# A change to a kernel

A Trainium2 kernel in raw Bass. Each change is traced through the code before it is run; then its result is given, and at the end why.

## The inputs

From the reference program:

~~~python
D_MODEL = 1024
BATCH = 1
SEQ = 1024
DEPTH = 1
GRID_W = 64
CTX_LEN = 256
D_RNN = D_MODEL
LRU_BLOCKS = 8
LRU_BLOCK_W = D_RNN // LRU_BLOCKS
LRU_CONV_W = 4
LRU_CONV_LEFT = 2
LRU_C = 8.0
NA_HEADS = 16
HEAD_DIM = 64
D_ATT = NA_HEADS * HEAD_DIM
NA_ROWS = 8
NA_COLS = 16
ROPE_BASE = 10000.0
D_FF = ((8 * D_MODEL // 3 + 127) // 128) * 128
FFN_CONV_W = 3
FFN_CONV_LEFT = 1
N_MOD = 6
EPS = 1e-6
NEG_INF = -1e30
IN_SPLITS = (D_RNN, D_RNN + D_ATT, D_RNN + 2 * D_ATT, 2 * D_RNN + 2 * D_ATT, 2 * D_RNN + 3 * D_ATT, 2 * D_RNN + 3 * D_ATT + D_MODEL)
IN_COLS = 2 * D_RNN + 3 * D_ATT + 2 * D_MODEL
CTX_KV_COLS = D_RNN + 2 * D_ATT
kernel_name = 'hybrid_rglru_natten_dit_block'
_drawn_inputs = setup_inputs
def setup_inputs(seed: int = 0) -> dict:
    key = jax.random.key(seed)
    ks = jax.random.split(key, 32)
    L = DEPTH
    def nrm(k, shape, scale):
        return jax.random.normal(k, shape, jnp.float32) * scale
    a0 = jax.random.uniform(ks[15], (L, 2, D_RNN), jnp.float32, 0.9, 0.999)
    return {
        'x': nrm(ks[0], (BATCH, SEQ, D_MODEL), 1.0),
        'c': nrm(ks[1], (BATCH, D_MODEL), 1.0),
        'ctx': nrm(ks[2], (BATCH, CTX_LEN, D_MODEL), 1.0),
        'c_ctx': nrm(ks[3], (D_MODEL,), 1.0),
        'w_mod': nrm(ks[4], (L, D_MODEL, N_MOD * D_MODEL), 0.5 * D_MODEL ** -0.5),
        'b_mod': nrm(ks[5], (L, N_MOD * D_MODEL), 0.02),
        'norm_mix_g': 1.0 + nrm(ks[6], (L, D_MODEL), 0.02),
        'norm_ffn_g': 1.0 + nrm(ks[7], (L, D_MODEL), 0.02),
        'w_in': nrm(ks[8], (L, D_MODEL, IN_COLS), D_MODEL ** -0.5),
        'lru_conv_w': nrm(ks[9], (L, LRU_CONV_W, D_RNN), LRU_CONV_W ** -0.5),
        'lru_conv_b': nrm(ks[10], (L, D_RNN), 0.02),
        'lru_wa': nrm(ks[11], (L, 2, LRU_BLOCKS, LRU_BLOCK_W, LRU_BLOCK_W), LRU_BLOCK_W ** -0.5),
        'lru_ba': nrm(ks[12], (L, 2, D_RNN), 0.02),
        'lru_wx': nrm(ks[13], (L, 2, LRU_BLOCKS, LRU_BLOCK_W, LRU_BLOCK_W), LRU_BLOCK_W ** -0.5),
        'lru_bx': nrm(ks[14], (L, 2, D_RNN), 0.02),
        'lru_lambda': jnp.log(a0) - jnp.log1p(-a0),
        'q_norm_g': 1.0 + nrm(ks[16], (L, HEAD_DIM), 0.02),
        'k_norm_g': 1.0 + nrm(ks[17], (L, HEAD_DIM), 0.02),
        'na_rpb': nrm(ks[18], (L, NA_HEADS, 2 * NA_ROWS - 1, 2 * NA_COLS - 1), 0.1),
        'w_rnn_out': nrm(ks[19], (L, D_RNN, D_MODEL), D_RNN ** -0.5),
        'w_na_out': nrm(ks[20], (L, D_ATT, D_MODEL), D_ATT ** -0.5),
        'w_out': nrm(ks[21], (L, D_MODEL, D_MODEL), D_MODEL ** -0.5),
        'w_up': nrm(ks[22], (L, D_MODEL, 2 * D_FF), D_MODEL ** -0.5),
        'ffn_conv_w': nrm(ks[23], (L, FFN_CONV_W, 2 * D_FF), FFN_CONV_W ** -0.5),
        'ffn_conv_b': nrm(ks[24], (L, 2 * D_FF), 0.02),
        'w_down': nrm(ks[25], (L, D_FF, D_MODEL), D_FF ** -0.5),
    }
def setup_inputs(seed=0):
    import zlib
    import numpy as np
    out = dict(_drawn_inputs(seed))
    spreads = {}
    factors = {'ctx': 4.167,
     'norm_mix_g': 8.0,
     'norm_ffn_g': 8.0,
     'lru_conv_b': 5.432,
     'lru_ba': 8.0,
     'lru_bx': 8.0,
     'q_norm_g': 8.0,
     'k_norm_g': 8.0,
     'na_rpb': 39.143,
     'ffn_conv_b': 8.0}
    for name, (base, spread) in spreads.items():
        noise = np.random.default_rng([zlib.crc32(name.encode()), seed]).standard_normal(out[name].shape)
        drawn = base * np.exp(spread * noise) if base else spread * noise
        out[name] = __import__('jax').numpy.asarray(drawn.astype(out[name].dtype))
    for name, factor in factors.items():
        out[name] = (out[name] * factor).astype(out[name].dtype)
    return out
~~~

## The kernel

This version passes the check below. Parts that the changes do not touch are left out, as marked.

~~~python
from contextlib import ExitStack
import numpy as np
import concourse.bass as bass
from concourse import mybir
F32 = mybir.dt.float32
F32R = mybir.dt.float32r
ALU = mybir.AluOpType
ACT = mybir.ActivationFunctionType
AX_X = mybir.AxisListType.X
P = 128
D = 1024
KC = D // P
T = 1024
C = 256
N = C + T
GW = 64
HD = 64
PAIRS = KC
NT = T // P
NCT = C // P
# ... lines 21 to 28 left out
HALF = 512
assert sum(GROUPS) == FC
KEY_ROW0 = [min(max(2 * t - WIN // 2, 0), 2 * NT - WIN) for t in range(NT)]
KEY_ROWS = [9 if 2 <= t <= 5 else 8 for t in range(NT)]
BIAS_ROW0 = [KEY_ROW0[t] - 2 * t + WIN - 1 for t in range(NT)]
BIAS_ROWS = 14
def three_passes(pe, out, w_hi, w_lo, x_hi, x_lo, chunks):
    last = None
# ... lines 37 to 39 left out
        last = pe.matmul(out, w_lo(k), x_hi(k), start=False, stop=(k == chunks - 1))
    return last
def build(nc, xT, ctxT, svec, w_mod, b_mod, gains, w_fm, w_qkv, lru_w, lru_p, qk_g, rpb,
          w_mix, w_ff, ffn_p, consts, outT, yr_d, yn_d, smr_d, smn_d, bias_d):
    with ExitStack() as top:
        def sem(name):
            return top.enter_context(nc.semaphore(name))
        def sbuf(stack, name, shape, dt=F32):
            return stack.enter_context(nc.sbuf_tensor(name, shape, dt))
        def psum(stack, name, shape):
            return stack.enter_context(nc.psum_tensor(name, shape, F32))
# ... lines 51 to 92 left out
        root = sem("a_root")
        scaled = sem("a_scaled")
        hi_done = sem("a_hi")
        dve_step = sem("a_dve_step")
# ... lines 97 to 167 left out
                def then(ins):
                    steps[0] += 1
                    ins.then_inc(dve_step, 1)
                    dve.wait_ge(dve_step, steps[0])
# ... lines 172 to 221 left out
XR, Q0, Q1, Q2, G, MR, MN = range(7)
# ... lines 223 to 226 left out
Q_TILES = NT + NCT
ATT = 2 * NT
def mixer_block(nc, sem, sbuf, psum, w_fm, w_qkv, lru_w, qk_g, bias_d, consts,
                eps, lrup, decay, xnh, xnl, yr_d, yn_d, smr_d, smn_d):
    with ExitStack() as st:
# ... lines 232 to 236 left out
        bias = sbuf(st, "bias", [P, 2, BIAS_ROWS + 2, GW])
        cst = sbuf(st, "cst", [P, P + 3 * GW + 2 * NT * HD])
        gqk = sbuf(st, "gqk", [P, 2, HD])
# ... lines 240 to 242 left out
        lw = sbuf(st, "lw", [P, 4, P])
        lp = sbuf(st, "lp", [P, 15])
        stat = sbuf(st, "stat", [P, ATT, 7])
        ysc = sbuf(st, "ysc", [P, ATT, 2])
        ytmp = sbuf(st, "ytmp", [P, 2, HD])
        zero = sbuf(st, "zero", [P, 3])
        one = sbuf(st, "one", [P, 1])
        ytok = sbuf(st, "ytok", [P, 4, P])
# ... lines 251 to 256 left out
        with ExitStack() as rnn:
# ... lines 258 to 260 left out
            xc = sbuf(rnn, "xc", [P, N])
            h0 = sbuf(rnn, "h0", [P, N])
            gD = sbuf(rnn, "gD", [P, N])
            gR = sbuf(rnn, "gR", [P, N])
            gI = sbuf(rnn, "gI", [P, N])
            gA = sbuf(rnn, "gA", [P, N])
            gel = sbuf(rnn, "gel", [P, T])
        att = st.enter_context(ExitStack())
        qpS = sbuf(att, "qpS", [P, 2, T], F32R)
        qrS = sbuf(att, "qrS", [P, 2, T], F32R)
        kS = sbuf(att, "kS", [P, 2, T], F32R)
        kX = sbuf(att, "kX", [P, 2, T], F32R)
        kcS = sbuf(att, "kcS", [P, 2, C], F32R)
        kcX = sbuf(att, "kcX", [P, 2, C], F32R)
        vS = sbuf(att, "vS", [P, Q_TILES, 2, P], F32R)
        with ExitStack() as rot:
            qrot = sbuf(rot, "qrot", [P, T])
# ... lines 278 to 284 stand in the diff
        o_ps = [psum(st, f"o_ps{b}", [P, HALF]) for b in range(2)]
        tr_banks = t_ps + o_ps
        raw_in = [sem(f"b_raw_in{s}") for s in range(3)]
        w_hi = sem("b_w_hi")
        w_lo = sem("b_w_lo")
        f_full = sem("b_f_full")
# ... lines 291 to 300 left out
        dve_step = sem("b_dve_step")
        rms_root = sem("b_rms_root")
        yr_ready = sem("b_yr_ready")
        yr_out = sem("b_yr_out")
# ... lines 305 to 318 stand in the diff
        set_done = sem("b_set_done")
        qk_done = sem("b_qk_done")
        bound_done = sem("b_bound_done")
        exp_done = sem("b_exp_done")
        pt_full = sem("b_pt_full")
        pt_hi = sem("b_pt_hi")
        pt_lo = sem("b_pt_lo")
        pv_done = sem("b_pv_done")
        y_step = sem("b_y_step")
        y_done = sem("b_y_done")
        yt_full = sem("b_yt_full")
# ... lines 330 to 337 left out
            return (fh[:, s, :, :].rearrange("p k c -> p (k c)"), fl[:, s, :, :].rearrange("p k c -> p (k c)"))
        values = qkv[:, :, 2 * P:3 * P].rearrange("p t (h f) -> p t h f", f=HD)
        def raw_wait(eng, u, i):
# ... lines 341 to 347 stand in the diff
            def _(sp):
                sp.dma_start(cst[:, :], consts).then_inc(const_in, 16)
                sp.dma_start(gqk[:, :, :], bass.AP(tensor=qk_g.tensor, offset=0, ap=[[0, P], [HD, 2], [1, HD]]))\
                  .then_inc(const_in, 16)
                def load(u, i):
                    if u in (Q0, Q1, Q2):
                        src = w_qkv[bass.ds(i, 1), :, 1024 * (u - Q0):1024 * (u - Q0) + 1024]
                    else:
                        src = w_fm[bass.ds(i * 4 + (u - 3 if u else 0), 1), :, :]
# ... lines 357 to 362 left out
                def store(dst, i, half, src, done):
                    rows = dst[bass.ds(i, 1), :, :] if half is None else \
                        dst[bass.ds(i, 1), :, HALF * half:HALF * half + HALF]
                    sp.dma_start(rows.rearrange("a p t -> (a p) t"), src).then_inc(done, 16)
                def turn(i, first, last):
                    if not first:
                        sp.wait_ge(bound_done, i * ATT)
# ... lines 370 to 372 left out
                    if not first:
                        sp.wait_ge(f_full, i * F_USES)
# ... lines 375 to 409 left out
            def _(pool):
                pool.memset(ssq[:, :, :], 1.0).then_inc(set_done, 1)
                pool.memset(zero[:, :], 0.0).then_inc(set_done, 1)
                pool.memset(one[:, :], 1.0).then_inc(set_done, 1)
                pool.wait_ge(set_done, 3)
                pool.wait_ge(const_in, 32)
                def turn(i, first):
                    if not first:
                        pool.wait_ge(qk_done, i * ATT)
# ... lines 419 to 430 left out
                    pool.wait_ge(bias_done, i * 3 + 3)
                    copies = 0
                    for n, (src, t0, tiles) in enumerate(TR_JOBS):
# ... lines 434 to 451 stand in the diff
                def f_bank(i, j):
                    if j >= 2:
                        pe.wait_ge(f_free, i * F_USES + j - 1)
                    return f_ps[j % 2]
                def fm(i, j, u, slot, c0, c1):
                    bank = f_bank(i, j)
                    return three_passes(pe, bank[:, 0:c1 - c0], lambda k: fh[:, slot, k, :],
                                        lambda k: fl[:, slot, k, :], lambda k: xnh[:, k, c0:c1],
                                        lambda k: xnl[:, k, c0:c1], KC).then_inc(f_full, 1)
# ... lines 461 to 464 left out
                def q_tile(i, t):
                    c0 = C + P * t if t < NT else P * (t - NT)
                    w0 = 0 if t < NT else P
                    if t >= 2:
                        pe.wait_ge(q_free, i * Q_TILES + t - 1)
                    last = three_passes(pe, q_ps[t % 2][:, w0:384], lambda k: xnh[:, k, c0:c0 + P],
# ... lines 471 to 496 stand in the diff
                            src = (qkv[:, t, 0:P] if dst is qpS else qkv[:, NT + t, P:2 * P] if dst is kcS
                                   else (qrot if dst is qrS else krot)[:, P * t:P * t + P])
                            last = pe.transpose(tr_banks[n % 4][:, P * (t - t0):P * (t - t0) + P], src, ident)
                        last.then_inc(tr_full, 1)
                def scores(i, u):
                    t, h = u // 2, u % 2
                    a, b = (f_ps if u % 2 == 0 else q_ps)
                    if u >= 2:
                        pe.wait_ge(exp_done, i * ATT + u - 1)
                    r0 = KEY_ROW0[t]
                    inner = KEY_ROWS[t] == 9
# ... lines 508 to 511 left out
                    if inner:
                        for part, k in enumerate((kS, kX)):
                            rows = k[:, h, :].rearrange("p (r c) -> p r c", c=GW)[:, r0:r0 + 9:8, :]
                            pe.matmul(b[:, 0:P], q, rows, start=(part == 0), stop=(part == 1))
                    for part, k in enumerate((kcS, kcX)):
                        last = pe.matmul(b[:, P:P + C], qpS[:, h, P * t:P * t + P], k[:, h, :],
# ... lines 518 to 524 stand in the diff
                    for b in range(4):
                        last = pe.transpose(t_ps[0][:, P * b:P * b + P], p[:, P * b:P * b + P], ident)
                    last.then_inc(pt_full, 1)
                    if u >= 1:
                        pe.wait_ge(pt_lo, i * (2 * ATT) + 2 * u)
# ... lines 530 to 535 left out
                def weighted_values(i, u):
                    t, h = u // 2, u % 2
                    out = o_ps[u % 2][:, 0:P]
                    pe.wait_ge(pt_lo, i * (2 * ATT) + 2 * u + 2)
                    if u == 0:
                        pe.wait_ge(v_lo, i + 1)
                    if u >= 2:
                        pe.wait_ge(y_done, i * ATT + u - 1)
# ... lines 544 to 553 left out
                    last.then_inc(pv_done, 1)
                def y_transposes(i, j):
                    pe.wait_ge(y_done, i * ATT + (8 * j + 8))
                    for b in range(4):
                        last = pe.transpose(o_ps[1][:, P * b:P * b + P], ytok[:, b, :], ident)
                    last.then_inc(yt_full, 1)
                def turn(i, first):
                    pe.wait_ge(w_lo, i * UNITS + XR + 1)
                    fm(i, 0, XR, 0, *SEGS[0])
                    if not first:
                        y_transposes(i - 1, 1)
# ... lines 565 to 598 stand in the diff
                            weighted_values(i, u - 1)
                    weighted_values(i, ATT - 1)
                    pe.wait_ge(exp_done, i * ATT + ATT)
# ... lines 602 to 607 left out
            def _(act):
                def split_hi(u, i):
                    raw_wait(act, u, i)
                    act.copy(hi_parts(u)[0], raw[:, RAW_SLOT[u], :]).then_inc(w_hi, 1)
                def f_evac(i, j, out, func, **kw):
                    act.wait_ge(f_full, i * F_USES + j + 1)
                    return act.activation(out, f_ps[j % 2][:, 0:out.shape[1]], func, **kw).then_inc(f_free, 1)
                def q_evac(i, t):
                    w0 = 0 if t < NT else P
                    act.wait_ge(q_full, i * Q_TILES + t + 1)
                    act.copy(qkv[:, t, w0:384], q_ps[t % 2][:, w0:384])
# ... lines 619 to 631 stand in the diff
                       .then_inc(decayed, 1)
                    act.activation(gR[:, :], gR[:, :], ACT.Tanh, scale=lp[:, 13 + d:14 + d])
                    act.wait_ge(decayed, 4 * i + 2 * d + 1)
                    act.activation(gD[:, :], gA[:, :], ACT.Square).then_inc(decayed, 1)
                def root(i, d):
                    act.wait_ge(one_minus, 2 * i + d + 1)
                    act.activation(gD[:, :], gD[:, :], ACT.Sqrt).then_inc(rooted, 1)
                def tr_high(i, jobs):
                    for n in jobs:
                        dst, t0, tiles = TR_JOBS[n]
                        if dst is kcS:
                            act.wait_ge(yr_ready, i + 1)
                        act.wait_ge(tr_full, i * len(TR_JOBS) + n + 1)
                        for h, rows in enumerate(HEAD_ROWS):
# ... lines 646 to 651 stand in the diff
                def soft(i, u):
# ... lines 653 to 661 stand in the diff
                    act.wait_ge(pt_full, i * (2 * ATT) + 2 * u + 1)
                    if u >= 2:
                        act.wait_ge(pv_done, i * ATT + u - 1)
                    act.copy(probT[0][u % 2][:, 0:4, :], t_ps[0][:, :].rearrange("p (a b) -> p a b", b=P))\
                       .then_inc(pt_hi, 1)
                    act.wait_ge(pt_full, i * (2 * ATT) + 2 * u + 2)
                    if KEY_ROWS[u // 2] == 9:
                        act.copy(probT[0][u % 2][0:GW, 4, :], t_ps[1][0:GW, 0:P])
                    act.copy(probT[0][u % 2][:, 5:7, :], t_ps[1][:, P:3 * P].rearrange("p (a b) -> p a b", b=P))\
                       .then_inc(pt_hi, 1)
                def y_evac(i, j):
                    act.wait_ge(yt_full, i * 2 + (j + 1))
                    if not (isinstance(i, int) and i == 0 and j == 0):
                        act.wait_ge(yt_out, i * 32 + j * 16)
                    act.copy(yT[:, :], o_ps[1][:, :]).then_inc(yt_ready, 1)
                def branch_gate(i, first, j):
                    if j or not first:
                        act.wait_ge(stage_out, i * 64 + j * 16)
                    f_evac(i, 17 + j, stage[:, :], ACT.Sigmoid)
                act.wait_ge(set_done, 3)
                split_hi(XR, 0)
                def turn(i, first, last):
                    if not first:
                        act.wait_ge(qk_done, i * ATT)
                    for u in (Q0, Q1, Q2):
                        split_hi(u, i)
                    f_evac(i, 0, pad[:, 2:2 + C], ACT.Copy)
                    if not first:
# ... lines 690 to 726 stand in the diff
                    for u in range(ATT):
                        probT_high(i, u)
                        if u + 2 < ATT:
# ... lines 730 to 738 left out
            def _(dve):
                def split_lo(u, i):
                    raw_wait(dve, u, i)
                    dve.wait_ge(w_hi, i * UNITS + u + 1)
                    hi, lo = hi_parts(u)
                    dve.tensor_tensor(lo, raw[:, RAW_SLOT[u], :], hi.bitcast(F32), ALU.subtract).then_inc(w_lo, 1)
                steps = [0]
                def then(ins):
                    steps[0] += 1
                    ins.then_inc(dve_step, 1)
                    dve.wait_ge(dve_step, base[0] + steps[0])
                base = [0]
# ... lines 751 to 769 left out
                def head_squares(i, t):
                    g0 = 0 if t < NT else 2
                    dve.wait_ge(q_free, i * Q_TILES + t + 1)
                    dve.tensor_reduce(ssq[:, t, g0:4], sqs[:, t % 2, HD * g0:256].rearrange("p (g f) -> p g f", f=HD),
                                      AX_X, ALU.add).then_inc(sq_used, 1)
                def gated_input(i, d):
                    dve.wait_ge(f_free, i * F_USES + 9 + 6 * d)
                    then(dve.tensor_tensor(gI[:, :], gI[:, :], xc[:, :], ALU.mult))
                def complement(i, d):
                    dve.wait_ge(decayed, 4 * i + 2 * d + 2)
                    dve.scalar_tensor_tensor(gD[:, :], gD[:, :], 1.0, gR[:, :], ALU.add, ALU.mult)\
                       .then_inc(one_minus, 1)
                def scan(i, d):
                    dve.wait_ge(rooted, 2 * i + d + 1)
                    then(dve.tensor_tensor(gI[:, :], gI[:, :], gD[:, :], ALU.mult))
                    if d == 0:
                        dve.tensor_tensor_scan(h0[:, :], gA[:, :], gI[:, :], 0.0, ALU.mult, ALU.add)\
                           .then_inc(gates_free, 1)
                    else:
                        then(dve.tensor_tensor_scan(gI[:, C - 1::-1], gA[:, C - 1::-1], gI[:, C - 1::-1], 0.0,
                                                    ALU.mult, ALU.add))
                        then(dve.tensor_tensor_scan(gI[:, N - 1:C - 1:-1], gA[:, N - 1:C - 1:-1],
                                                    gI[:, N - 1:C - 1:-1], gI[:, 0:1], ALU.mult, ALU.add))
                        last = dve.tensor_tensor(h0[:, C:N], h0[:, C:N], gI[:, C:N], ALU.add)
                        then(last)
                def rnn_out(i):
                    dve.wait_ge(f_free, i * F_USES + 17)
                    dve.tensor_tensor(gel[:, :], gel[:, :], h0[:, C:N], ALU.mult).then_inc(yr_ready, 1)
                def head_norm(i, col, tiles, g):
                    x = qkv[:, 0:tiles, P * col:P * col + P].rearrange("p t (h f) -> p t h f", f=HD)
# ... lines 800 to 811 stand in the diff
                    x = qkv[:, 0:NT, P * col:P * col + P].rearrange("p t (h f) -> p t h f", f=HD)
                    dve.tensor_tensor(o4, x, cosT.unsqueeze(2).broadcast_to([P, NT, 2, HD]), ALU.mult)
                    for h in range(2):
# ... lines 815 to 820 left out
                    dve.tensor_tensor(out, out, swp[:, :], ALU.add).then_inc(done, 1)
                def tr_low(i, jobs):
                    for n in jobs:
                        dst, t0, tiles = TR_JOBS[n]
                        cols = slice(P * t0, P * (t0 + tiles))
                        dve.wait_ge(tr_hi, i * len(TR_JOBS) + n + 1)
                        for h, rows in enumerate(HEAD_ROWS):
                            last = dve.tensor_tensor(dst[HEAD_ROWS[1 - h], h, cols],
                                                     tr_banks[n % 4][rows, 0:P * tiles],
                                                     dst[rows, h, cols].bitcast(F32), ALU.subtract)
                        last.then_inc(tr_lo, 1)
                def v_low(i):
# ... lines 833 to 844 stand in the diff
                        out=p[:, inner:8, :], in0=a[:, 0:HALF - GW * inner].rearrange("p (r c) -> p r c", c=GW),
                        in1=bias[:, h, e:e + 8 - inner, :], scale=1.0, scalar=-3.0e38, op0=ALU.add, op1=ALU.max,
                        accum_out=stat[:, u, 1:2])
                    if inner:
                        last = dve.tensor_tensor_reduce(
# ... lines 850 to 884 stand in the diff
                def turn(i, first, last):
                    base[0] = 1 + i * STEPS
                    steps[0] = 0
# ... lines 888 to 909 stand in the diff
                    dve.tensor_scalar(v, v, -0.5 / HD, -0.5 * EPS, ALU.mult, ALU.add)
# ... lines 911 to 945 stand in the diff
        wh = sbuf(st, "wh_c", [P, 2, KC, P], F32R)
        wl = sbuf(st, "wl_c", [P, 2, KC, P], F32R)
# ... lines 948 to 958 left out
        part = sem("c_part")
# ... lines 960 to 962 left out
        with nc.Block() as block:
# ... lines 964 to 973 left out
            def _(pool):
# ... lines 975 to 980 left out
                for n in range(2, units):
                    src = (smr_d, smn_d, xT)[n // KC]
                    pool.wait_ge(free, 2 * n - 2)
                    pool.dma_start(aux[:, n % 2, :], src[n % KC]).then_inc(aux_in[n % 2], 16)
# ... lines 985 to 1102 left out
        squared, sq_used, root, rstd_done = sem("d_squared"), sem("d_sq_used"), sem("d_root"), sem("d_rstd")
# ... lines 1104 to 1283 left out
    col = np.arange(GW)
# ... lines 1285 to 1300 left out
    tiles = lambda a: a.reshape(NT, P, HD).transpose(1, 0, 2).reshape(P, NT * HD)
# ... lines 1302 to 1308 left out
    cols = lambda v: v.reshape(-1, P).T
    blocks = lambda w: w.reshape(w.shape[0] // P, P, w.shape[1] // P, P).transpose(2, 1, 0, 3)
    w_in = a["w_in"][0].reshape(KC, P, 7, KC, P)
    fm = w_in[:, :, [0, 3, 5, 6]].transpose(3, 2, 1, 0, 4).reshape(4 * KC, P, D)
# ... lines 1313 to 1350 left out
~~~

## The check

Each version is built for the chip and then run in the instruction-level simulator with its race detector on. The run must end, and the outputs must be finite and agree with the reference within bounds. A version can fail by a data race, a semaphore race, a deadlock, NaN or inf, wrong values, a read of memory that it has not written, or a refusal by the build. The simulator fills memory that was never written with NaN and refuses most reads of bytes that still belong to an earlier tile.

## Change 1, to the kernel above

~~~diff
--- before.py
+++ after.py
@@ -278,7 +278,7 @@
             krot = sbuf(rot, "krot", [P, T])
             swp = sbuf(rot, "swp", [P, T])
         probT = [[sbuf(att, f"probT{part}{n}", [P, 7, P], F32R) for n in range(2)] for part in "HL"]
-        prob = [sbuf(att, f"prob{n}", [P, 13, GW]) for n in range(2)]
+        prob = [sbuf(att, f"prob{n}", [P, 13, GW]) for n in range(3)]
         f_ps = [psum(st, f"f_ps{b}", [P, HALF]) for b in range(2)]
         q_ps = [psum(st, f"q_ps{b}", [P, HALF]) for b in range(2)]
         t_ps = [psum(st, f"t_ps{b}", [P, HALF]) for b in range(2)]
@@ -305,14 +305,15 @@
         stage_out = sem("b_stage_out")
         rope_q = sem("b_rope_q")
         rope_k = sem("b_rope_k")
-        k_normed = sem("b_k_normed")
+        normed = sem("b_normed")
         tr_full = sem("b_tr_full")
         tr_hi = sem("b_tr_hi")
         tr_lo = sem("b_tr_lo")
         v_hi = sem("b_v_hi")
         v_lo = sem("b_v_lo")
         zeroed = sem("b_zeroed")
-        exchanged = sem("b_exchanged")
+        high_exchanged = sem("b_high_exchanged")
+        low_exchanged = sem("b_low_exchanged")
         bias_in = sem("b_bias_in")
         bias_done = sem("b_bias_done")
         const_in = sem("b_const_in")
@@ -341,7 +342,9 @@
             use, uses = RAW_USE[u]
             eng.wait_ge(raw_in[RAW_SLOT[u]], (i * uses + use + 1) * 16)
         SEGS = ((0, C), (C, C + HALF), (C + HALF, N))
-        TR_JOBS = ((qpS, 0, 4), (qpS, 4, 4), (kcS, 0, 2), (qrS, 0, 4), (qrS, 4, 4), (kS, 0, 4), (kS, 4, 4))
+        TR_JOBS = ((kcS, 0, 2), (kS, 0, 4), (kS, 4, 4), (qpS, 0, 4), (qpS, 4, 4), (qrS, 0, 4), (qrS, 4, 4))
+        GATES_AFTER = {1: (0, (0, 1)), 2: (0, (2, 3)), 3: (0, (4, 5)),
+                       7: (1, (0, 1)), 8: (1, (2, 3)), 9: (1, (4, 5))}
         HEAD_ROWS = (slice(0, HD), slice(HD, P))
         with nc.Block() as block:
             @block.sync
@@ -434,18 +437,17 @@
                         if src is kS or src is kcS:
                             pool.wait_ge(tr_lo, i * len(TR_JOBS) + n + 1)
                             cols = slice(P * t0, P * (t0 + tiles))
-                            for h in range(2):
-                                for r in range(2):
-                                    if copies:
-                                        pool.wait_ge(exchanged, i * 12 + copies)
-                                    copies += 1
-                                    part = src[HEAD_ROWS[r], h, cols].bitcast(F32)
-                                    pool.tensor_tensor((kX if src is kS else kcX)[HEAD_ROWS[1 - r], h, cols],
-                                                       part, one[HEAD_ROWS[r], :].broadcast_to(part.shape),
-                                                       ALU.mult).then_inc(exchanged, 1)
+                            for h, rows in enumerate(HEAD_ROWS):
+                                if copies:
+                                    pool.wait_ge(low_exchanged, i * 6 + copies)
+                                copies += 1
+                                part = src[HEAD_ROWS[1 - h], h, cols].bitcast(F32)
+                                pool.tensor_tensor((kX if src is kS else kcX)[rows, h, cols], part,
+                                                   one[HEAD_ROWS[1 - h], :].broadcast_to(part.shape),
+                                                   ALU.mult).then_inc(low_exchanged, 1)
                 turn(0, True)
                 with pool.Fori(1, PAIRS) as i:
-                    pool.wait_ge(exchanged, i * 12)
+                    pool.wait_ge(low_exchanged, i * 6)
                     turn(i, False)
             @block.tensor
             def _(pe):
@@ -471,26 +473,23 @@
                                         lambda k: xnl[:, k, c0:c0 + P], lambda k: qh[:, k, w0:384],
                                         lambda k: ql[:, k, w0:384], KC)
                     last.then_inc(q_full, 1)
-                def gates(i, d):
-                    if d == 0:
+                def gate_pieces(i, d, pieces):
+                    if d == 0 and pieces[0] == 0:
                         pe.wait_ge(lw_in, i * 16 + 16)
                         pe.wait_ge(conv_done, i + 1)
-                    j = 3 + 6 * d
-                    for g in range(2):
-                        for c0, c1 in SEGS:
-                            bank = f_bank(i, j)
-                            pe.matmul(bank[:, 0:c1 - c0], lw[:, 2 * g + d, :], xc[:, c0:c1],
-                                             start=True, stop=True).then_inc(f_full, 1)
-                            j += 1
+                    for n in pieces:
+                        c0, c1 = SEGS[n % 3]
+                        bank = f_bank(i, 3 + 6 * d + n)
+                        pe.matmul(bank[:, 0:c1 - c0], lw[:, 2 * (n // 3) + d, :], xc[:, c0:c1],
+                                  start=True, stop=True).then_inc(f_full, 1)
                 def transposes(i, jobs):
                     for n in jobs:
                         dst, t0, tiles = TR_JOBS[n]
                         if n == 0:
-                            pe.wait_ge(k_normed, i + 1)
-                        if n == 3:
+                            pe.wait_ge(normed, i * 2 + 2)
+                            pe.wait_ge(rope_k, i + 1)
+                        if n == 5:
                             pe.wait_ge(rope_q, i + 1)
-                        if n == 5:
-                            pe.wait_ge(rope_k, i + 1)
                         if n >= 4:
                             pe.wait_ge(tr_lo, i * len(TR_JOBS) + n - 3)
                         for t in range(t0, t0 + tiles):
@@ -518,7 +517,7 @@
                                          start=(part == 0), stop=(part == 1))
                     last.then_inc(qk_done, 1)
                 def prob_transposes(i, u):
-                    p = prob[u % 2][:, :, :].rearrange("p r c -> p (r c)")
+                    p = prob[u % 3][:, :, :].rearrange("p r c -> p (r c)")
                     pe.wait_ge(exp_done, i * ATT + u + 1)
                     if u >= 1:
                         pe.wait_ge(pt_lo, i * (2 * ATT) + 2 * u - 1)
@@ -565,34 +564,30 @@
                     fm(i, 1, XR, 0, *SEGS[1])
                     fm(i, 2, XR, 0, *SEGS[2])
                     pe.wait_ge(w_lo, i * UNITS + Q2 + 1)
-                    for t in range(4):
+                    for t in range(Q_TILES):
                         q_tile(i, t)
-                    gates(i, 0)
-                    for t in range(4, 7):
-                        q_tile(i, t)
-                    gates(i, 1)
-                    for t in range(7, Q_TILES):
-                        q_tile(i, t)
+                        if t in GATES_AFTER:
+                            gate_pieces(i, *GATES_AFTER[t])
                     fm_block(i, 15, G, SEGS[1:])
                     pe.wait_ge(w_lo, i * UNITS + MR + 1)
                     fm(i, 17, MR, 0, *SEGS[1])
+                    fm(i, 18, MR, 0, *SEGS[2])
                     transposes(i, range(0, 3))
-                    fm(i, 18, MR, 0, *SEGS[2])
-                    transposes(i, range(3, 5))
                     pe.wait_ge(w_lo, i * UNITS + MN + 1)
                     fm(i, 19, MN, 1, *SEGS[1])
-                    transposes(i, range(5, 7))
+                    transposes(i, range(3, 7))
                     fm(i, 20, MN, 1, *SEGS[2])
                     pe.wait_ge(f_free, i * F_USES + F_USES)
                     pe.wait_ge(q_free, i * Q_TILES + Q_TILES)
                     pe.wait_ge(tr_lo, i * len(TR_JOBS) + len(TR_JOBS))
-                    pe.wait_ge(exchanged, i * 12 + 12)
+                    pe.wait_ge(high_exchanged, i * 6 + 6)
+                    pe.wait_ge(low_exchanged, i * 6 + 6)
                     scores(i, 0)
                     scores(i, 1)
                     for u in range(ATT):
-                        prob_transposes(i, u)
                         if u + 2 < ATT:
                             scores(i, u + 2)
+                        prob_transposes(i, u)
                         if u == 9:
                             y_transposes(i, 0)
                         if u >= 1:
@@ -619,13 +614,13 @@
                     if t >= 2:
                         act.wait_ge(sq_used, i * Q_TILES + t - 1)
                     act.activation(sqs[:, t % 2, w0:256], q_ps[t % 2][:, w0:256], ACT.Square).then_inc(q_free, 1)
-                def gates(i, d):
-                    if d == 1:
+                def gate_pieces(i, d, pieces):
+                    if d == 1 and pieces[0] == 0:
                         act.wait_ge(gates_free, i + 1)
-                    for g, out in enumerate((gR, gI)):
-                        for n, (c0, c1) in enumerate(SEGS):
-                            f_evac(i, 3 + 6 * d + 3 * g + n, out[:, c0:c1], ACT.Sigmoid,
-                                   bias=lp[:, 5 + 2 * g + d:6 + 2 * g + d])
+                    for n in pieces:
+                        c0, c1 = SEGS[n % 3]
+                        f_evac(i, 3 + 6 * d + n, (gR, gI)[n // 3][:, c0:c1], ACT.Sigmoid,
+                               bias=lp[:, 5 + 2 * (n // 3) + d:6 + 2 * (n // 3) + d])
                 def decays(i, d):
                     act.wait_ge(f_free, i * F_USES + 9 + 6 * d)
                     act.activation(gA[:, :], gR[:, :], ACT.Exp, scale=lp[:, 11 + d:12 + d])\
@@ -646,6 +641,12 @@
                             last = act.copy(dst[rows, h, P * t0:P * (t0 + tiles)],
                                             tr_banks[n % 4][rows, 0:P * tiles])
                         last.then_inc(tr_hi, 1)
+                        if dst is kS or dst is kcS:
+                            act.wait_ge(tr_hi, i * len(TR_JOBS) + n + 1)
+                            for h, rows in enumerate(HEAD_ROWS):
+                                act.copy((kX if dst is kS else kcX)[HEAD_ROWS[1 - h], h, P * t0:P * (t0 + tiles)],
+                                         dst[rows, h, P * t0:P * (t0 + tiles)].bitcast(F32))\
+                                    .then_inc(high_exchanged, 1)
                 def v_high(i):
                     act.wait_ge(yr_ready, i + 1)
                     act.copy(vS[:, :, :, 0:HD], values).then_inc(v_hi, 1)
@@ -653,9 +654,9 @@
                     b = (f_ps if u % 2 == 0 else q_ps)[1]
                     act.wait_ge(bound_done, i * ATT + u + 1)
                     rows = KEY_ROWS[u // 2]
-                    act.activation(prob[u % 2][:, 0:rows, :], prob[u % 2][:, 0:rows, :], ACT.Exp,
+                    act.activation(prob[u % 3][:, 0:rows, :], prob[u % 3][:, 0:rows, :], ACT.Exp,
                                    bias=stat[:, u, 4:5], accum_out=stat[:, u, 5:6])
-                    act.activation(prob[u % 2][:, 9:13, :], b[:, P:P + C].rearrange("p (r c) -> p r c", c=GW),
+                    act.activation(prob[u % 3][:, 9:13, :], b[:, P:P + C].rearrange("p (r c) -> p r c", c=GW),
                                    ACT.Exp, bias=stat[:, u, 4:5], accum_out=stat[:, u, 6:7])\
                        .then_inc(exp_done, 1)
                 def probT_high(i, u):
@@ -690,37 +691,34 @@
                         y_evac(i - 1, 1)
                     f_evac(i, 1, pad[:, 261:261 + HALF], ACT.Copy)
                     f_evac(i, 2, pad[:, 261 + HALF:261 + T], ACT.Copy)
-                    for t in range(4):
+                    for t in range(Q_TILES):
                         q_evac(i, t)
-                    split_hi(G, i)
-                    gates(i, 0)
-                    q_evac(i, 4)
-                    decays(i, 0)
-                    q_evac(i, 5)
-                    root(i, 0)
-                    q_evac(i, 6)
-                    gates(i, 1)
-                    q_evac(i, 7)
-                    decays(i, 1)
-                    split_hi(MR, i)
-                    q_evac(i, 8)
-                    q_evac(i, 9)
-                    root(i, 1)
+                        if t in GATES_AFTER:
+                            gate_pieces(i, *GATES_AFTER[t])
+                        if t == 3:
+                            decays(i, 0)
+                        if t == 4:
+                            root(i, 0)
+                        if t == 5:
+                            split_hi(G, i)
+                        if t == 6:
+                            split_hi(MR, i)
                     act.wait_ge(sq_used, i * Q_TILES + Q_TILES)
                     act.activation(rstd[:, 0, :, :], ssq[:, :, :], ACT.Sqrt, bias=eps[:, :], scale=1.0 / HD)\
                        .then_inc(rms_root, 1)
+                    decays(i, 1)
+                    root(i, 1)
                     f_evac(i, 15, gel[:, 0:HALF], ACT.Gelu_apprx_tanh)
                     f_evac(i, 16, gel[:, HALF:T], ACT.Gelu_apprx_tanh)
                     split_hi(MN, i)
                     branch_gate(i, first, 0)
+                    branch_gate(i, first, 1)
                     tr_high(i, range(0, 3))
-                    branch_gate(i, first, 1)
-                    tr_high(i, range(3, 5))
+                    v_high(i)
                     if not last:
                         split_hi(XR, i + 1)
                     branch_gate(i, first, 2)
-                    v_high(i)
-                    tr_high(i, range(5, 7))
+                    tr_high(i, range(3, 7))
                     branch_gate(i, first, 3)
                     soft(i, 0)
                     soft(i, 1)
@@ -800,12 +798,7 @@
                     then(dve.tensor_tensor(x, x, ssq[:, 0:tiles, 2 * col:2 * col + 2].unsqueeze(3)
                                            .broadcast_to([P, tiles, 2, HD]), ALU.mult))
                     gb = g.unsqueeze(1).unsqueeze(1).broadcast_to([P, tiles, 2, HD])
-                    last = dve.tensor_tensor(x, x, gb, ALU.mult)
-                    if col == 0:
-                        then(last)
-                    else:
-                        last.then_inc(k_normed, 1)
-                        dve.wait_ge(k_normed, i + 1)
+                    dve.tensor_tensor(x, x, gb, ALU.mult).then_inc(normed, 1)
                 def rotate(i, col, out, done):
                     o4 = out.rearrange("p (t h f) -> p t h f", h=2, f=HD)
                     s4 = swp[:, :].rearrange("p (t h f) -> p t h f", h=2, f=HD)
@@ -833,12 +826,18 @@
                     dve.wait_ge(v_hi, i + 1)
                     dve.tensor_tensor(vS[:, :, :, HD:P], values, vS[:, :, :, 0:HD].bitcast(F32), ALU.subtract)\
                        .then_inc(v_lo, 1)
-                def bound(i, u):
+                def mark(ins):
+                    steps[0] += 1
+                    ins.then_inc(dve_step, 1)
+                    return steps[0]
+                def needs(step):
+                    dve.wait_ge(dve_step, base[0] + step)
+                def raw_maxima(i, u):
                     t, h = u // 2, u % 2
                     a, b = (f_ps if u % 2 == 0 else q_ps)
                     inner = KEY_ROWS[t] == 9
                     e = BIAS_ROW0[t] - 1 + inner
-                    p = prob[u % 2]
+                    p = prob[u % 3]
                     dve.wait_ge(qk_done, i * ATT + u + 1)
                     dve.tensor_reduce(stat[:, u, 0:1], b[:, P:P + C], AX_X, ALU.max)
                     last = dve.tensor_tensor_reduce(
@@ -850,35 +849,54 @@
                             out=p[:, 0:9:8, :], in0=b[:, 0:P].rearrange("p (r c) -> p r c", c=GW),
                             in1=bias[:, h, BIAS_ROWS:, :], scale=1.0, scalar=-3.0e38, op0=ALU.add, op1=ALU.max,
                             accum_out=stat[:, u, 2:3])
-                    then(last)
-                    then(dve.tensor_reduce(stat[:, u, 3:4], stat[:, u, 0:2 + inner], AX_X, ALU.max))
-                    dve.tensor_scalar(stat[:, u, 4:5], stat[:, u, 3:4], -1.0, None, ALU.mult)\
-                       .then_inc(bound_done, 1)
-                def probT_low(i, u):
-                    dve.wait_ge(pt_hi, i * (2 * ATT) + 2 * u + 1)
-                    dve.tensor_tensor(probT[1][u % 2][:, 0:4, :], t_ps[0][:, :].rearrange("p (a b) -> p a b", b=P),
-                                      probT[0][u % 2][:, 0:4, :].bitcast(F32), ALU.subtract).then_inc(pt_lo, 1)
-                    dve.wait_ge(pt_hi, i * (2 * ATT) + 2 * u + 2)
-                    if KEY_ROWS[u // 2] == 9:
-                        dve.tensor_tensor(probT[1][u % 2][0:GW, 4, :], t_ps[1][0:GW, 0:P],
-                                          probT[0][u % 2][0:GW, 4, :].bitcast(F32), ALU.subtract)
-                    dve.tensor_tensor(probT[1][u % 2][:, 5:7, :],
-                                      t_ps[1][:, P:3 * P].rearrange("p (a b) -> p a b", b=P),
-                                      probT[0][u % 2][:, 5:7, :].bitcast(F32), ALU.subtract).then_inc(pt_lo, 1)
-                def y_out(i, u):
-                    t, h = u // 2, u % 2
-                    dve.wait_ge(exp_done, i * ATT + u + 1)
-                    then(dve.tensor_tensor(ysc[:, u, 0:1], stat[:, u, 5:6], stat[:, u, 6:7], ALU.add))
-                    then(dve.reciprocal(ysc[:, u, 1:2], ysc[:, u, 0:1]))
-                    dve.wait_ge(pv_done, i * ATT + u + 1)
-                    then(dve.tensor_scalar(ytmp[:, u % 2, :], o_ps[u % 2][:, 0:HD], ysc[:, u, 1:2], None, ALU.mult))
-                    if u == 8:
-                        dve.wait_ge(yt_full, i * 2 + 1)
-                    if u == 0 and not (isinstance(i, int) and i == 0):
-                        dve.wait_ge(yt_full, i * 2)
-                    dve.scalar_tensor_tensor(ytok[:, t % 4, HD * h:HD * h + HD], o_ps[u % 2][:, HD:P],
-                                             ysc[:, u, 1:2], ytmp[:, u % 2, :], ALU.mult, ALU.add)\
-                       .then_inc(y_done, 1)
+                    return mark(last)
+                def probT_low(i, u, bank):
+                    inner = KEY_ROWS[u // 2] == 9
+                    hi, lo = probT[0][u % 2], probT[1][u % 2]
+                    dve.wait_ge(pt_hi, i * (2 * ATT) + (2 * u + bank + 1))
+                    if bank == 0:
+                        dve.tensor_tensor(lo[:, 0:4, :], t_ps[0][:, :].rearrange("p (a b) -> p a b", b=P),
+                                          hi[:, 0:4, :].bitcast(F32), ALU.subtract).then_inc(pt_lo, 1)
+                    else:
+                        if inner:
+                            dve.tensor_tensor(lo[0:GW, 4, :], t_ps[1][0:GW, 0:P], hi[0:GW, 4, :].bitcast(F32),
+                                              ALU.subtract)
+                        dve.tensor_tensor(lo[:, 5:7, :], t_ps[1][:, P:3 * P].rearrange("p (a b) -> p a b", b=P),
+                                          hi[:, 5:7, :].bitcast(F32), ALU.subtract).then_inc(pt_lo, 1)
+                def attention_step(i, low, bound, out):
+                    if bound is not None:
+                        maxima = raw_maxima(i, bound)
+                    if out is not None:
+                        dve.wait_ge(exp_done, i * ATT + out + 1)
+                        total = mark(dve.tensor_tensor(ysc[:, out, 0:1], stat[:, out, 5:6], stat[:, out, 6:7], ALU.add))
+                    if bound is not None:
+                        needs(maxima)
+                        inner = KEY_ROWS[bound // 2] == 9
+                        top = mark(dve.tensor_reduce(stat[:, bound, 3:4], stat[:, bound, 0:2 + inner], AX_X, ALU.max))
+                    if out is not None:
+                        needs(total)
+                        inverse = mark(dve.reciprocal(ysc[:, out, 1:2], ysc[:, out, 0:1]))
+                    if bound is not None:
+                        needs(top)
+                        dve.tensor_scalar(stat[:, bound, 4:5], stat[:, bound, 3:4], -1.0, None, ALU.mult)\
+                           .then_inc(bound_done, 1)
+                    if low is not None:
+                        probT_low(i, low, 0)
+                        probT_low(i, low, 1)
+                    if out is not None:
+                        t, h = out // 2, out % 2
+                        needs(inverse)
+                        dve.wait_ge(pv_done, i * ATT + out + 1)
+                        half = mark(dve.tensor_scalar(ytmp[:, out % 2, :], o_ps[out % 2][:, 0:HD], ysc[:, out, 1:2],
+                                                      None, ALU.mult))
+                        if out == 8:
+                            dve.wait_ge(yt_full, i * 2 + 1)
+                        if out == 0 and not (isinstance(i, int) and i == 0):
+                            dve.wait_ge(yt_full, i * 2)
+                        needs(half)
+                        dve.scalar_tensor_tensor(ytok[:, t % 4, HD * h:HD * h + HD], o_ps[out % 2][:, HD:P],
+                                                 ysc[:, out, 1:2], ytmp[:, out % 2, :], ALU.mult, ALU.add)\
+                           .then_inc(y_done, 1)
                 dve.wait_ge(const_in, 32)
                 then(dve.tensor_scalar(gqk[:, 0, :], gqk[:, 0, :], HD ** -0.5, None, ALU.mult))
                 split_lo(XR, 0)
@@ -888,22 +906,18 @@
                     for u in (Q0, Q1, Q2):
                         split_lo(u, i)
                     conv(i, first)
-                    for t in range(4):
+                    for t in range(Q_TILES):
                         head_squares(i, t)
-                    split_lo(G, i)
-                    gated_input(i, 0)
-                    head_squares(i, 4)
-                    complement(i, 0)
-                    head_squares(i, 5)
-                    scan(i, 0)
-                    head_squares(i, 6)
+                        if t == 3:
+                            gated_input(i, 0)
+                            complement(i, 0)
+                        if t == 4:
+                            scan(i, 0)
+                        if t == 5:
+                            split_lo(G, i)
+                        if t == 6:
+                            split_lo(MR, i)
                     gated_input(i, 1)
-                    head_squares(i, 7)
-                    complement(i, 1)
-                    split_lo(MR, i)
-                    head_squares(i, 8)
-                    head_squares(i, 9)
-                    scan(i, 1)
                     dve.wait_ge(rms_root, i + 1)
                     rt, v = rstd[:, 0, :, :], ssq[:, :, :]
                     then(dve.reciprocal(rt, rt))
@@ -911,35 +925,34 @@
                     then(dve.tensor_tensor(rstd[:, 1, :, :], rt, rt, ALU.mult))
                     then(dve.tensor_tensor(v, v, rstd[:, 1, :, :], ALU.mult))
                     then(dve.scalar_tensor_tensor(v, v, 1.5, rt, ALU.add, ALU.mult))
+                    head_norm(i, 1, Q_TILES, gqk[:, 1, :])
                     head_norm(i, 0, NT, gqk[:, 0, :])
-                    rotate(i, 0, qrot[:, :], rope_q)
+                    complement(i, 1)
+                    scan(i, 1)
+                    dve.wait_ge(normed, i * 2 + 1)
+                    rotate(i, 1, krot[:, :], rope_k)
                     rnn_out(i)
                     split_lo(MN, i)
-                    head_norm(i, 1, Q_TILES, gqk[:, 1, :])
                     tr_low(i, range(0, 3))
-                    rotate(i, 1, krot[:, :], rope_k)
-                    tr_low(i, range(3, 5))
+                    dve.wait_ge(normed, i * 2 + 2)
+                    rotate(i, 0, qrot[:, :], rope_q)
                     if not last:
                         split_lo(XR, i + 1)
+                    tr_low(i, range(3, 7))
                     v_low(i)
-                    tr_low(i, range(5, 7))
                     dve.wait_ge(bias_done, 3 * i + 3)
                     dve.wait_ge(yr_out, i * 16 + 16)
-                    bound(i, 0)
-                    bound(i, 1)
+                    attention_step(i, None, 0, None)
+                    attention_step(i, None, 1, None)
                     for u in range(ATT):
-                        probT_low(i, u)
-                        if u + 2 < ATT:
-                            bound(i, u + 2)
-                        if u >= 1:
-                            y_out(i, u - 1)
-                    y_out(i, ATT - 1)
+                        attention_step(i, u, u + 2 if u + 2 < ATT else None, u - 1 if u >= 1 else None)
+                    attention_step(i, None, None, ATT - 1)
                     assert steps[0] == STEPS, steps[0]
                 turn(0, True, False)
                 with dve.Fori(1, PAIRS - 1) as i:
                     turn(i, False, False)
                 turn(PAIRS - 1, False, True)
-STEPS = 3 + 1 + 6 + 1 + 1 + 1 + 4 + 1 + 3 + 3 + ATT * 5 - 1
+STEPS = 3 + 1 + 6 + 1 + 1 + 1 + 4 + 1 + 3 + 3 + ATT * 5 - 2
 def merge_block(nc, sem, sbuf, psum, xT, w_mix, mod, x1, yr_d, yn_d, smr_d, smn_d):
     with ExitStack() as st:
         raw = sbuf(st, "raw_c", [P, 2, 1024])
~~~

### Trace

1. The diff in order.
- `prob`: two buffers become three, in SBUF stack `att`.
- Semaphores: `k_normed` becomes `normed`; `exchanged` splits into `high_exchanged` and `low_exchanged`.
- `TR_JOBS` is reordered (kcS, kS, kS, qpS, qpS, qrS, qrS); `GATES_AFTER` is new.
- Pool copies only low halves to kX/kcX.
- PE: gate pieces, new transpose waits, scores(u+2) ahead of prob_transposes(u), `prob[u % 3]`.
- ACT: gate pieces, high copies to kX/kcX, prob index, turn order.
- DVE: `head_norm` without its final wait, `attention_step`, turn order, `STEPS` down by one.

2. Space. The third prob adds 13·64·4 = 3328 bytes per partition. Visible att buffers: qpS, qrS, kS, kX 32768; kcS, kcX 4096; vS 10240; probT 14336; prob now 9984; total 71424. The declarations of `raw`, `fh`, `qkv` and the normalized input are left out, so the full total cannot be formed. A refusal for space stays possible.

3. Exchange. `tr_high` puts high values in `dst[HEAD_ROWS[h], h]`; `tr_low` puts low values in the opposite rows. The swapped copy needs high in `HEAD_ROWS[1-h]` and low in `HEAD_ROWS[h]`. ACT writes the first, Pool the second: disjoint and complete. ACT first waits for its own `tr_hi` at 7i+n+1; Pool waits for `tr_lo`. Three jobs times two heads give 6 on each semaphore; PE waits for 6i+6 on both, and Pool's loop entry waits for 6i. Starts at partitions 0 and 64 already serve cross-half writes in `tr_low`. On ACT the Trainium skill does not state a rule against different input and output start partitions.

4. Do `att` writes land on live rnn buffers? Job 0 is now kcS, and ACT waits `yr_ready >= i+1` there, so every high copy into kcS, kS, kX, qpS and qrS follows rnn_out. That is earlier protection than before. `v_high` keeps its own wait. PE starts job 0 after `rope_k`, which DVE issues after scan(i, 1), whose last operation is closed by `then`. The q weights have been consumed too, since PE issues q tiles first.

5. Rotations. krot and swp may cover gate buffers, but rotate(1) follows scan(1). It now precedes rnn_out: could krot cover h0 or gel? krot spans 47104+4096 = 51200 to 55296 from the stack base, between qrot and swp. The old rotate(0) wrote qrot and swp before rnn_out, so those areas held neither input. From gel's start h0 lies 25600 bytes lower; gel lies either above swp or below qrot or exactly on krot. The last would already have let the krot write race the store, because only the later `yr_out` wait covers that store. So krot is clear. The swp reuse by rotate(0) follows tr_low(0..2), which depends on `rope_k` through PE and ACT.

6. normed. head_norm(1) gives 2i+1, head_norm(0) 2i+2; both come from DVE, a strict FIFO queue by the Trainium skill's tensor engine page. rotate(1) waits 2i+1, rotate(0) 2i+2, PE 2i+2. The two calls work on different columns of qkv. Every reader has its wait.

7. Gates and q tiles, i=0. PE issues pieces 0,1 after tile 1, 2,3 after tile 2, 4,5 after tile 3, then 9 to 14 after tiles 7, 8, 9: j = 3..8 and 9..14 in order, with ACT in the same sequence. DVE t=3 waits f_free 9, which ACT gives after q_evac(3). ACT t=4 runs q_evac(4), needing sq_used 3 from head_squares(2), then root(0), needing one_minus from DVE t=3. scan(0) gives gates_free before ACT's t=7 wait. decays(1) follows that wait, so gA and gD are free. rms_root is issued before root(1) waits for complement(1), which follows the head norms: no cycle.

8. Weight slots. The split order remains Q0,Q1,Q2,G,MR,MN,XR. split_hi(MR) follows evacuation of XR's banks; split_hi(XR, i+1) follows branch_gate(1), hence fm(18). The raw load loop is partly left out, but the relative order of splits and stage gates is unchanged.

9. Transposes. Jobs 0..3 take t0,t1,o0,o1; jobs 4,5,6 wait for tr_lo 1,2,3. DVE supplies all three before rotate(0) and gives rope_q before PE's job 5 needs it. fm(20) waits f_free 19 from branch_gate(1), and ACT reads j=20 only after tr_high(3..6). This chain proceeds.

10. Attention, u=0: PE scores(2) waits exp_done 1, then transposes prob[0]; DVE writes prob[2]. At u=1, raw_maxima(3) writes prob[0]; it waits qk_done 4, whose scores(3) PE issues after prob_transposes(0). The skill says matmuls complete in program order, so that read is over. Middle u=8: raw_maxima(10) writes prob[1], last read by transposes(7), same order. Last u=15: bound is None and out=14; the final call takes out=15. scores(u+2) waits exp_done u+1, covering ACT's read of the same bank pair.

11. Deadlock at u=9: scores(11) needs exp_done 10, from soft(9), which does not need prob_transposes(9). y_transposes(0) needs y_done 8, given by DVE step 8 with out=7. DVE step 9, out=8, waits yt_full 1, issued before weighted_values(8). No cycle. probT_low(u) waits ACT only, and pt_lo 2u-1 comes from DVE step u-1.

12. Vector dependencies. maxima, total, top, inverse and half are each waited for before their reader: `needs(maxima)` before column 3, `needs(total)` before the reciprocal, `needs(top)` before negation, `needs(inverse)` and `needs(half)` before use. Increments share one FIFO. Count: five per unit, as before (2 + 3); only head_norm(0) lost a step, so STEPS minus one matches the assert.

13. Left-out lines of the second transpose bank use the local `p`, so the index change reaches them. The two-buffer `probT` keeps its pv_done wait.

14. Weighing: the riskiest new access is raw_maxima(u+2) into prob[(u+2)%3], closed by `dve.wait_ge(qk_done, i * ATT + u + 1)` with the PE order. Residual doubt lies in the unseen space total. The forecast is a pass.

Verdict before the run: it passes the check (chance of passing: 83 in 100).

### Result

The version passed the check.

## Why change 1 passed

A near version failed with a data race:

~~~text
PsumBankConflict: PSUM bank conflict (core 0): DVE READ(t_ps0) and the earlier Activation READ(t_ps0) both use PSUM bank 4, partitions 0-31, and nothing orders them: the earlier instruction is Activation instruction #85 and engine DVE is only synchronized with Activation instructions through #84.
Prior Instruction I-3155 : ACT TensorCopy out=[dt.float32r@kcX_set+32768:[[512, 64], [1, 256]]] in=[dt.float32@t_ps0_set:[[512, 64], [1, 256]]]  update:S[b_high_exchanged]++1
[cut]
~~~

From that version to this one (the hunks that bear on the fault; 4 others are left out):

~~~diff
--- before.py
+++ after.py
@@ -493,6 +493,4 @@
                         if n >= 4:
                             pe.wait_ge(tr_lo, i * len(TR_JOBS) + n - 3)
-                        if n == 4:
-                            pe.wait_ge(high_exchanged, i * 6 + 6)
                         for t in range(t0, t0 + tiles):
                             src = (qkv[:, t, 0:P] if dst is qpS else qkv[:, NT + t, P:2 * P] if dst is kcS
@@ -645,7 +643,9 @@
                         last.then_inc(tr_hi, 1)
                         if dst is kS or dst is kcS:
+                            act.wait_ge(tr_hi, i * len(TR_JOBS) + n + 1)
                             for h, rows in enumerate(HEAD_ROWS):
                                 act.copy((kX if dst is kS else kcX)[HEAD_ROWS[1 - h], h, P * t0:P * (t0 + tiles)],
-                                         tr_banks[n % 4][rows, 0:P * tiles]).then_inc(high_exchanged, 1)
+                                         dst[rows, h, P * t0:P * (t0 + tiles)].bitcast(F32))\
+                                    .then_inc(high_exchanged, 1)
                 def v_high(i):
                     act.wait_ge(yr_ready, i + 1)
~~~

The exposed place is the new exchange in `tr_high`. DVE's `tr_low` starts reading `tr_banks[n % 4]` once `tr_hi` has counted job n. In the near version ACT made its `kcX`/`kX` copies after that increment, with `tr_banks[n % 4]` as source. The message names ACT's copy from `t_ps0` into `kcX`, updating `b_high_exchanged`, as #85, and says DVE is synchronized only through #84. So `tr_hi` did not cover it, and both engines read bank 4, partitions 0-31.

Here the copy reads `dst[rows, h, ...]` in SBUF, so ACT's last touch of the bank is the copy that carries `tr_hi`. Its new source was written on the same engine, and `act.wait_ge(tr_hi, i * len(TR_JOBS) + n + 1)` orders that read after the write.

The PE wait on `high_exchanged` at n == 4 could go too: `tr_lo` follows `tr_hi`, which now follows every ACT read of the transpose bank.

The deciding rule is in the message and in the Trainium skill's PSUM page: two engines may not access one bank and quadrant together, reads against reads included. By that page the two reads would raise an error on trn2 if they overlapped in time; the near version was not run there.

The trace in hindsight. The outcome was right, but the decisive risk was only partly closed. Step 3 found ACT's own `tr_hi` wait and the disjoint halves of `kX`, yet never asked which memory the exchange reads while `tr_low` reads the bank. Step 9 named the banks and the `tr_lo` waits 1, 2, 3 without saying that no ACT bank read remains after `tr_hi`. Step 10 does close the rotation of three `prob` buffers, and step 12's five marks per unit agree with `STEPS`. Step 13 rested on left-out lines for the second transpose bank; step 2 could not form the space total, and step 5 inferred placement. The pass settles the space doubt and shows no reported fault in the other two.

To carry over. When a copy is added after the increment that releases a PSUM bank to another engine, check whether it reads the bank or SBUF: two engines reading one bank and quadrant must be ordered, and an SBUF source written on the same engine needs a wait that covers the write, or an explicit drain.
